# A change to a kernel

A Trainium2 kernel in raw Bass for eight cores. Each change is traced through the code before it is run; then its result is given, and at the end why.

## The inputs

From the reference program:

~~~python
D_MODEL = 1024
BATCH = 1
SEQ = 512
DEPTH = 2
N_EVEN = (DEPTH + 1) // 2
N_ODD = DEPTH // 2
D_FF = 2816
MIX_WIDTH = D_MODEL
ATTN_WIDTH = MIX_WIDTH // 2
DIFF_HEADS = 4
DIFF_HEAD_DIM = ATTN_WIDTH // (2 * DIFF_HEADS)
DIFF_V_DIM = 2 * DIFF_HEAD_DIM
POOL_WIDTH = MIX_WIDTH - ATTN_WIDTH
POOL_GROUPS = 4
POOL_GROUP_DIM = POOL_WIDTH // POOL_GROUPS
POOL_WINDOWS = (2, 4, 8, 16)
EVEN_IN = 3 * ATTN_WIDTH + POOL_WIDTH
CONV_WIDTH = 3
CONV_DIM = D_MODEL
Q_BLOCK = 128
EPS = 1e-6
kernel_name = "hybrid_diffattn_pool_shortconv_macaron"
_drawn_inputs = setup_inputs
def setup_inputs(seed: int = 0) -> dict:
    key = jax.random.key(seed)
    ks = iter(jax.random.split(key, 32))
    f32 = jnp.float32
    def nrm(shape, fan_in):
        return jax.random.normal(next(ks), shape, f32) * (fan_in ** -0.5)
    def gain(shape):
        return jnp.ones(shape, f32) + 0.05 * jax.random.normal(next(ks), shape, f32)
    return {
        "x": jax.random.normal(next(ks), (BATCH, SEQ, D_MODEL), f32),
        "ffn1_norm": gain((DEPTH, D_MODEL)),
        "ffn1_w_gate": nrm((DEPTH, D_MODEL, D_FF), D_MODEL),
        "ffn1_w_up": nrm((DEPTH, D_MODEL, D_FF), D_MODEL),
        "ffn1_w_down": nrm((DEPTH, D_FF, D_MODEL), D_FF),
        "ffn2_norm": gain((DEPTH, D_MODEL)),
        "ffn2_w_gate": nrm((DEPTH, D_MODEL, D_FF), D_MODEL),
        "ffn2_w_up": nrm((DEPTH, D_MODEL, D_FF), D_MODEL),
        "ffn2_w_down": nrm((DEPTH, D_FF, D_MODEL), D_FF),
        "mix_norm": gain((DEPTH, D_MODEL)),
        "even_w_in": nrm((N_EVEN, D_MODEL, EVEN_IN), D_MODEL),
        "even_w_out": nrm((N_EVEN, MIX_WIDTH, D_MODEL), MIX_WIDTH),
        "q_gain": gain((N_EVEN, DIFF_HEAD_DIM)),
        "k_gain": gain((N_EVEN, DIFF_HEAD_DIM)),
        "subln_gain": gain((N_EVEN, DIFF_V_DIM)),
        "lambda_q1": 0.1 * jax.random.normal(next(ks), (N_EVEN, DIFF_HEAD_DIM), f32),
        "lambda_k1": 0.1 * jax.random.normal(next(ks), (N_EVEN, DIFF_HEAD_DIM), f32),
        "lambda_q2": 0.1 * jax.random.normal(next(ks), (N_EVEN, DIFF_HEAD_DIM), f32),
        "lambda_k2": 0.1 * jax.random.normal(next(ks), (N_EVEN, DIFF_HEAD_DIM), f32),
        "w_pool": nrm((N_EVEN, POOL_GROUPS, POOL_GROUP_DIM, POOL_GROUP_DIM), POOL_GROUP_DIM),
        "pool_scale": gain((N_EVEN, POOL_WIDTH)),
        "odd_w_in": nrm((N_ODD, D_MODEL, 3 * CONV_DIM), D_MODEL),
        "conv_w": nrm((N_ODD, CONV_WIDTH, CONV_DIM), CONV_WIDTH),
        "odd_w_out": nrm((N_ODD, CONV_DIM, D_MODEL), CONV_DIM),
    }
def setup_inputs(seed=0):
    import zlib
    import numpy as np
    out = dict(_drawn_inputs(seed))
    spreads = {}
    factors = {'lambda_k2': 3.644}
    for name, (base, spread) in spreads.items():
        noise = np.random.default_rng([zlib.crc32(name.encode()), seed]).standard_normal(out[name].shape)
        drawn = base * np.exp(spread * noise) if base else spread * noise
        out[name] = __import__('jax').numpy.asarray(drawn.astype(out[name].dtype))
    for name, factor in factors.items():
        out[name] = (out[name] * factor).astype(out[name].dtype)
    return out
~~~

## The kernel

This version passes the check below. Parts that the changes do not touch are left out, as marked.

~~~python
from contextlib import ExitStack
import numpy as np
from concourse import mybir
F32 = mybir.dt.float32
F32R = mybir.dt.float32r
ALU = mybir.AluOpType
ACT = mybir.ActivationFunctionType
AX_X = mybir.AxisListType.X
CORES = 8
P = 128
D = 1024
T = 512
FF = 2816
NB = D // P
TB = T // P
FT = FF // P
GROUPS = (4, 3, 3, 3, 3, 3, 3)
HEADS = 4
HD = 64
# ... lines 20 to 25 left out
OWN = T // CORES
ROWS = OWN + CONV - 1
POOL_ROWS = ROWS + max(WINDOWS) - 1
UNIT = 8 * P
CHUNK = 512
HALVES = D // CHUNK
HALF_NB = NB // 2
CHUNKS = [(c, min(CHUNK, FF - c)) for c in range(0, FF, CHUNK)]
RAW = 20
GX_SLOTS = 8
X_SLOTS = 2
EXTRA = GX_SLOTS + X_SLOTS
SPLIT = 4
MORE_SPLIT = 3
LAG = 2
# ... lines 41 to 46 stand in the diff
U_K = FFN_UNITS
U_Q = U_K + 4
U_V = U_Q + 4
U_U = U_V + 4
U_EVEN_OUT = U_U + 4
U_FFN = [U_EVEN_OUT + 8, U_EVEN_OUT + 8 + FFN_UNITS]
U_ODD = U_FFN[1] + FFN_UNITS
U_ODD_OUT = U_ODD + 24
U_FFN.append(U_ODD_OUT + 8)
ODD_ORDER = (("c", 0), ("h", 0), ("c", 1), ("h", 1), ("b", 0), ("b", 1))
ODD_END = {which: U_ODD + 4 * (i + 1) for i, which in enumerate(ODD_ORDER)}
ODD_END["c", 0] += 2
UNITS = U_FFN[2] + FFN_UNITS
FFN_GU = 2 * NB * FF // UNIT
FFN_DOWN = FFN_UNITS - FFN_GU
FIRST_EXTRA = U_U + RAW
BEFORE_X = 10
FIRST_MORE = U_EVEN_OUT + 4
# ... lines 65 to 71 stand in the diff
COL_QGAIN = COL_PSCALE + HEADS
COL_KGAIN, COL_SUB, N_COLS = COL_QGAIN + 1, COL_QGAIN + 2, COL_QGAIN + 3
TURN_NORM = (2, 3, 4, 5)
FIRST_TILES = 2
FIRST_KS = ((0, 1), (2, 3), (4, 5), (6, 7))
WARM = 14
GATE_BANKS = (0, 2)
DOWN_BANKS = (4, 5, 6, 7)
SPREAD_BANK = 7
KV_BANK, Q_BANK, STAT_BANK, U_BANK = 0, 4, 5, 7
# ... lines 82 to 89 left out
PAIR_HEADS = 2
TURN_BANKS = (4, 5)
RES_BANKS = (6, 7)
# ... lines 93 to 99 left out
def down_order(tiles):
    early = range(len(DOWN_BANKS))
    return ([(m, k) for m in early for k in range(tiles - 1)] + [(m, tiles - 1) for m in early]
            + [(m, k) for m in range(len(DOWN_BANKS), NB) for k in range(tiles)])
def stream_plan():
# ... lines 105 to 107 left out
    def rows(name, layer, k, nk, col, width=CHUNK):
        units.append([(name, layer, k + j, col, width) for j in range(nk)])
    def chunk(name, layer, col, width=CHUNK, ks=(0, NB)):
        nk = UNIT // width
        for k in range(ks[0], ks[1], nk):
            rows(name, layer, k, nk, col, width)
    def ffn(which, layer):
        gate, up, down = (f"{which}_w_{kind}" for kind in ("gate", "up", "down"))
        for ks in ((0, HALF_NB), (HALF_NB, NB)):
            chunk(gate, layer, 0, CHUNK, ks)
            chunk(up, layer, 0, CHUNK, ks)
        for col, width in CHUNKS[1:]:
# ... lines 120 to 124 left out
        for ks in order:
            for n in range(HALVES):
                chunk(name, 0, n * CHUNK, CHUNK, ks)
    for q, n in enumerate(GROUPS):
# ... lines 129 to 136 left out
        tiles = [("ffn1_w_down", 0, first + k, m * P, P) for m, k in down_order(n)]
# ... lines 138 to 145 left out
    for which, half in ODD_ORDER:
# ... lines 147 to 156 left out
def raw_slots():
    slots, uses, before = [], [], []
    last, count = {}, {}
# ... lines 160 to 170 left out
        last[slot] = u
    return slots, uses, before
def split_slots():
    slots, before, counts, last = [], [], [], {}
    count, first = 0, None
    for u in range(UNITS):
# ... lines 177 to 179 left out
        else:
            if u < FIRST_MORE:
                slot = count % SPLIT
            else:
                first = count if first is None else first
                at = (count - first) % (SPLIT + MORE_SPLIT)
# ... lines 186 to 192 left out
def build(nc, x_in, stream, params, w_pool, lambdas, mask_in, windows_in, ident_in, pairs_in, halo_in, out):
    raw_slot, raw_use, slot_before = raw_slots()
    split_slot, split_before, split_count = split_slots()
    with ExitStack() as ctx:
        def sb(name, shape, dt=F32):
            return ctx.enter_context(nc.sbuf_tensor(name, shape, dt))
        def sem(name):
            return ctx.enter_context(nc.semaphore(name))
        with ExitStack() as later:
            def second_part(name, shape, dt=F32):
                return later.enter_context(nc.sbuf_tensor(name, shape, dt))
# ... lines 204 to 206 left out
        with ExitStack() as over_x:
            values = over_x.enter_context(nc.sbuf_tensor("values", [P, TB, T], F32))
            probs = over_x.enter_context(nc.sbuf_tensor("probs", [ROWS, 2, 2, T], F32))
        x = sb("x", [P, NB, T])
        with ExitStack() as over_h:
            def attention(name, shape):
                return over_h.enter_context(nc.sbuf_tensor(name, shape, F32))
# ... lines 214 to 220 left out
        with nc.sbuf_tensor("hs", [P, FT, 2, ROWS], F32R) as hs:
            pass
        with nc.sbuf_tensor("hs_pairs", [P, FT, 2, OWN], F32R) as hs_pairs:
            pass
        with nc.sbuf_tensor("kT", [P, HEADS, T], F32) as kT:
            pass
        R = sb("R", [P, T])
        acc = sb("acc", [P, T])
        gbuf = sb("gbuf", [P, T])
        ubuf = sb("ubuf", [P, T])
        squares = sb("squares", [P, 2, T])
# ... lines 232 to 237 stand in the diff
            pass
        ys = sb("ys", [P, NB, 2, ROWS], F32R)
        g32 = sb("g32", [P, NB, ROWS])
        x_tok = sb("x_tok", [ROWS, D])
        with ExitStack() as over_tok:
            over_tok.enter_context(nc.sbuf_tensor("other_tok", [P, 3, CHUNK], F32))
            gx_own = over_tok.enter_context(nc.sbuf_tensor("gx_own", [P, NB, 2, POOL_ROWS], F32R))
        act_tok = sb("act_tok", [P, 2, CHUNK])
        hid_tok = sb("hid_tok", [P, 2, CHUNK])
        square_tok = sb("square_tok", [P, 2, CHUNK])
        u_tok = hid_tok[0:POOL_ROWS, 0, :]
        mask = act_tok[0:ROWS, 0, :]
        windows = act_tok[0:POOL_ROWS, 1, 0:HEADS * ROWS].rearrange("p (a n) -> p a n", n=ROWS)
        pairs = sb("pairs", [P, OWN])
        repeat = sb("repeat", [OWN, P])
# ... lines 253 to 270 left out
        zb = sb("zb", [P, HALVES, HALF_NB, ROWS])
        ps = ctx.enter_context(nc.psum_tensor("ps", [P, 8, T], F32))
# ... lines 273 to 294 left out
        (tok_new, tok_squared, tok_norm, xT_ps, g32_new, ghi_done, gs_ready, tok_silu,
         hid_new, hidT_ps, hs_hi, hs_ready, c_taken, z_new, b_taken, zT_ps, bT_ps, z_taken, conv_new, conv_hi,
         conv_ready, factor_ps, factor_ready, pair_gate, pair_up, pair_ps, pair_silu, pair_new, pair_hi,
         pair_ready, pair_low, step, pool_step) = (sem(n) for n in (
             "tok_new tok_squared tok_norm xT_ps g32_new ghi_done gs_ready tok_silu "
             "hid_new hidT_ps hs_hi hs_ready c_taken z_new b_taken zT_ps bT_ps z_taken conv_new conv_hi "
             "conv_ready factor_ps factor_ready pair_gate pair_up pair_ps pair_silu pair_new pair_hi "
             "pair_ready pair_low step pool_step").split())
        def raw_unit(u):
            slot = raw_slot[u]
            return raw[:, slot, :] if slot < RAW else raw_more[:, slot - RAW, :]
# ... lines 306 to 310 left out
        def splittable(u, used):
            return u < UNITS and (split_before[u] is None or split_before[u] < used)
# ... lines 313 to 315 left out
        def down_count(q, m):
            blocks = [(g, b) for g in range(q + 1) for b in range(NB) if g < q or b <= m]
            return sum(not down_last(g, b)[1] for g, b in blocks)
        def hidden_count(f, c):
            return len(CHUNKS) * f + c + 1
        def up_end(f, c):
            return U_FFN[f] + sum(2 * NB * width // UNIT for _, width in CHUNKS[:c + 1])
        def gate_end(f, c):
            return up_end(f, c) - (NB * CHUNKS[c][1] // UNIT if c else HALF_NB * CHUNK // UNIT)
        def turn_end(s, n):
            if s in (0, 3):
                return (U_EVEN_OUT, U_ODD_OUT)[s // 3] + 6 + 2 * n
            return U_FFN[{1: 0, 2: 1, 4: 2}[s]] + FFN_GU + (n + 1) * FFN_DOWN // HALVES
        def xT(n):
            return ps[:, TURN_BANKS[n], 0:HALF_NB * ROWS].rearrange("p (k n) -> p k n", n=ROWS)
        def spread(columns, width):
            return columns.unsqueeze(2).to_broadcast([P, columns.shape[1], width])
        block = ctx.enter_context(nc.Block())
        @block.sync
        def _(sp):
            def load(u):
                if slot_before[u] in WHOLE:
                    sp.wait_ge(w_used, slot_before[u] + 1)
                elif slot_before[u] is not None:
                    sp.wait_ge(lo_done, split_count[slot_before[u]])
# ... lines 341 to 344 left out
                sp.dma_start(raw_unit(u), stream[u]).then_inc(raw_in[raw_slot[u]], 16)
            def x_blocks(i):
                own = slice(X_BLOCKS[i], X_BLOCKS[i + 1])
                sp.dma_start(x[:, own, :], x_in[:, own, :]).then_inc(x_in_done[i], 16)
            sp.dma_start(raw_unit(0)[:, 0:CHUNK], stream[0, :, 0:CHUNK]).then_inc(first_half, 16)
            sp.dma_start(raw_unit(0)[:, CHUNK:], stream[0, :, CHUNK:]).then_inc(raw_in[raw_slot[0]], 16)
# ... lines 351 to 354 left out
            for dst, src in ((lam_rows[:, :, :], lambdas), (ident[:, :], ident_in), (mask, mask_in),
                             (windows, windows_in), (pool_w[:, :, :], w_pool), (halo[:, :], halo_in),
                             (pairs[:, :], pairs_in[:, 0:OWN]), (repeat[:, :], pairs_in[0:OWN, OWN:])):
                sp.dma_start(dst, src).then_inc(consts_in, 16)
            for u in range(4, UNITS):
                load(u)
            for n in range(HALVES):
                sp.wait_ge(tok_new, 2 * 4 + n + 1)
                sp.dma_start(out[:, n * CHUNK:(n + 1) * CHUNK],
                             x_tok[0:OWN, n * CHUNK:(n + 1) * CHUNK]).then_inc(stored, 16)
            sp.wait_ge(stored, 16 * HALVES)
        N_CONSTS = 8 * 16
        @block.gpsimd
        def _(pool):
# ... lines 369 to 371 left out
            for r in range(2):
# ... lines 373 to 377 left out
                for m in range(NB):
                    pool.wait_ge(sq_done, NB * r + m + 1)
                    pool.tensor_tensor(acc[:, :], acc[:, :], squares[:, m % 2, :],
                                       ALU.add).then_inc(sq_added, 1)
                    pool.wait_ge(sq_added, NB * r + m + 1)
            steps = [0]
            def then(instruction):
                steps[0] += 1
                instruction.then_inc(pool_step, 1)
                pool.wait_ge(pool_step, steps[0])
            def inverse_root(r, mean, total, count, power):
                then(pool.tensor_scalar(mean, total, 1.0 / count, EPS, ALU.mult, ALU.add))
# ... lines 390 to 392 left out
            for i in range(TB + 1):
                rows = P if i < TB else ROWS
                pool.wait_ge(qk_summed, i + 1)
                inverse_root(qk_rs[0:rows, i, :], qk_ms[0:rows, i, :], qk_ss[0:rows, i, :], HD,
                             minus_half[0:rows, :]).then_inc(qk_factors, 1)
            for i in range(HEADS // PAIR_HEADS):
                own = slice(i * PAIR_HEADS, (i + 1) * PAIR_HEADS)
                pool.wait_ge(o_summed, i + 1)
                inverse_root(o_rs[:, own], o_ms[:, own], o_ss[:, own], P,
                             minus_half[0:ROWS, 0:PAIR_HEADS]).then_inc(o_factors, 1)
            for s in range(len(TURN_NORM)):
                pool.wait_ge(tok_squared, 2 * s + 2)
                then(pool.tensor_tensor(ms1[:, :], ss[:, 0:1], ss[:, 1:2], ALU.add))
                inverse_root(R2[:, :], ms1[:, :], ms1[:, :], D, minus_half[0:ROWS, 0:1]).then_inc(tok_norm, 1)
        @block.tensor
        def _(pe):
            def wait_unit(u):
                if u in WHOLE:
# ... lines 411 to 418 stand in the diff
                pe.matmul(dst, hi, moving_lo, start=False, stop=False)
                return pe.matmul(dst, lo, moving_hi, start=False, stop=end)
            def row_product(dst, tokens_hi, tokens_lo, u, i, width, begin, end):
                hi, lo = (w[:, i * width:(i + 1) * width] for w in split_unit(u))
# ... lines 423 to 441 stand in the diff
                return u
            def row_units(bank, tokens, u, ks, n_k, width=CHUNK, rows=ROWS, first_k=0, last_k=None):
                per_unit = UNIT // width
                last_k = n_k - 1 if last_k is None else last_k
                for j, k in enumerate(range(*ks)):
                    if j % per_unit == 0:
# ... lines 448 to 454 stand in the diff
                    if j % per_unit == per_unit - 1:
                        done.then_inc(w_used, 1)
                        u += 1
                return u
            def square_sums(bank, signal):
                for tb in range(TB):
                    done = pe.matmul(ps[:, bank, tb:tb + 1], acc[:, tb * P:(tb + 1) * P], ones[:, 0:1],
                                     start=True, stop=True)
                done.then_inc(signal, 1)
            def first_tiles():
                banks = [tile_bank(t) + kind for t in range(FIRST_TILES) for kind in range(2)]
                hi, lo = split_unit(0)
                pe.wait_ge(hi_first, 1)
                pe.wait_ge(xhi_done, 1)
                for i, bank in enumerate(banks):
                    pe.matmul(ps[:, bank, :], hi[:, i * P:(i + 1) * P], gx[:, 0, 0, :], start=True, stop=False)
                pe.wait_ge(gx_ready, 1)
                for i, bank in enumerate(banks):
                    pe.matmul(ps[:, bank, :], hi[:, i * P:(i + 1) * P], gx[:, 0, 1, :], start=False, stop=False)
                pe.wait_ge(lo_first, 1)
                for i, bank in enumerate(banks):
                    pe.matmul(ps[:, bank, :], lo[:, i * P:(i + 1) * P], gx[:, 0, 0, :], start=False, stop=False)
                for u, ks in enumerate(FIRST_KS):
# ... lines 478 to 481 left out
                    for k in ks[u == 0:]:
                        pe.wait_ge(gx_ready, k + 1)
                        for i, bank in enumerate(banks):
                            done = tile_product(ps[:, bank, :], u, k % 2 * len(banks) + i,
# ... lines 486 to 498 left out
            def down(q, u0):
                tiles, per_unit = GROUPS[q], UNIT // P
                if q == 0:
                    pe.wait_ge(up_scaled, FIRST_TILES + 1)
                for i, (m, k) in enumerate(down_order(tiles)):
# ... lines 504 to 506 left out
                    if i % per_unit == 0:
                        wait_unit(u0 + i // per_unit)
# ... lines 509 to 525 left out
            def all_tokens(u0, j):
                wait_unit(u0 + j)
                ks = (2 * j, 2 * j + 1)
# ... lines 529 to 532 left out
                pe.wait_ge(gx_ready, NB + ks[1] + 1)
# ... lines 534 to 540 left out
            pe.wait_ge(up_scaled, FT)
# ... lines 542 to 556 left out
            def scores(hd):
                if hd:
                    pe.wait_ge(exp_done, hd)
                for c in range(2):
                    part = slice(c * HD, (c + 1) * HD)
# ... lines 562 to 620 left out
            def transpose_tokens(s, n):
                pe.wait_ge(tok_new, 2 * s + n + 1)
                for j in range(HALF_NB):
                    at = n * CHUNK + j * P
# ... lines 625 to 627 left out
            def first_chunks(s, u, banks, units=row_units, gs=gs):
                pe.wait_ge(g32_new if u in WHOLE else gs_ready, 2 * s + 1)
# ... lines 630 to 635 left out
                pe.wait_ge(g32_new if u in WHOLE else gs_ready, 2 * s + 2)
# ... lines 637 to 653 left out
            def ffn(f, s):
                u = first_chunks(s, U_FFN[f], (0, 1))
                for c in range(1, len(CHUNKS)):
                    if c >= 2:
                        pe.wait_ge(hid_new, hidden_count(f, c - 2))
                    width = CHUNKS[c][1]
# ... lines 660 to 662 left out
                last = len(CHUNKS) - 1
                pe.wait_ge(hs_ready, hidden_count(f, last - 2))
                u = row_units(RES_BANKS[0], hs, u, (0, 8), FT)
                transpose_hidden(f, last)
                pe.wait_ge(hs_ready, hidden_count(f, last - 1))
                u = row_units(RES_BANKS[0], hs, u, (8, 4 * last), FT)
                pe.wait_ge(hs_ready, hidden_count(f, last))
                u = row_units(RES_BANKS[0], hs, u, (4 * last, FT), FT)
                u = row_units(RES_BANKS[1], hs, u, (0, 6), FT)
                transpose_tokens(s + 1, 0)
                row_units(RES_BANKS[1], hs, u, (6, FT), FT)
            def add_pairs(c):
                pe.wait_ge(pair_up, c + 1)
                pe.wait_ge(pair_gate, c + 1)
                if c >= 2:
                    pe.wait_ge(pair_new, c - 1)
                for kind, src in enumerate((act_tok, hid_tok)):
                    for j in range(CHUNKS[c][1] // P):
                        at = kind * CHUNK // 2 + j * OWN
                        done = pe.matmul(ps[:, TURN_BANKS[c % 2], at:at + OWN], src[:, c % 2, j * P:(j + 1) * P],
                                         pairs[:, :], start=True, stop=True)
                done.then_inc(pair_ps, 1)
            def last_ffn(s):
                u = first_chunks(s, U_FFN[2], (0, 1), pair_units, gs_pairs)
                for c in range(1, len(CHUNKS)):
                    if c >= 2:
                        pe.wait_ge(pair_up, c - 1)
                        pe.wait_ge(pair_gate, c - 1)
                    width = CHUNKS[c][1]
                    u = pair_units(GATE_BANKS[c % 2], gs_pairs, u, (0, NB), NB, width)
                    add_pairs(c - 1)
                    pe.wait_ge(factor_ready, 1)
                    u = pair_units(GATE_BANKS[c % 2] + 1, gs_pairs, u, (0, NB), NB, width)
# ... lines 696 to 707 stand in the diff
                    done = pe.transpose(ps[:, OT_BANKS[i], hd * ROWS:(hd + 1) * ROWS],
                                        act_tok[0:ROWS, 0, hd * P:(hd + 1) * P], ident[0:ROWS, 0:ROWS])
                done.then_inc(oT_ps, 1)
            for i, (n, k) in enumerate(EVEN_OUT):
                if i == 0:
                    pe.wait_ge(pool_scaled, 1)
                if i == 2:
                    transpose_weights(3)
                if U_EVEN_OUT + i not in WHOLE:
# ... lines 717 to 726 left out
                row_units(RES_BANKS[n], ys, U_EVEN_OUT + i, (k, k + 2), NB, first_k=HALF_NB, last_k=HALF_NB - 1)
            ffn(0, 0)
            ffn(1, 1)
            def transpose_conv(half, bank, src, ready, done_sem):
                pe.wait_ge(ready, half + 1)
                for j in range(HALF_NB):
                    done = pe.transpose(ps[:, bank, j * ROWS:(j + 1) * ROWS],
                                        src[0:ROWS, half, j * P:(j + 1) * P], ident[0:ROWS, 0:ROWS])
# ... lines 735 to 746 left out
            transpose_conv(0, BT_BANK, square_tok, b_taken, bT_ps)
# ... lines 748 to 759 left out
        def _(act):
            rounded = [0]
            def ahead(used, before=UNITS):
                while rounded[0] < before and splittable(rounded[0], used):
                    u = rounded[0]
                    rounded[0] += 1
                    if u in WHOLE:
                        continue
                    act.wait_ge(raw_in[raw_slot[u]], 16 * (raw_use[u] + 1))
                    if split_before[u] is not None:
                        act.wait_ge(w_used, split_before[u] + 1)
                    act.activation(split_unit(u)[0], raw_unit(u), ACT.Copy).then_inc(hi_done, 1)
            def gain(norm, m):
                return cols[:, NB * norm + m:NB * norm + m + 1]
            def first_gx(m):
                if m in X_BLOCKS:
                    act.wait_ge(x_in_done[X_BLOCKS.index(m)], 16)
                act.activation(gx[:, m, 0, :], x[:, m, :], ACT.Copy, scale=gain(0, m)).then_inc(xhi_done, 1)
# ... lines 778 to 786 left out
            act.activation(split_unit(0)[0][:, 0:CHUNK], raw_unit(0)[:, 0:CHUNK], ACT.Copy).then_inc(hi_first, 1)
# ... lines 788 to 790 left out
            act.activation(split_unit(0)[0][:, CHUNK:], raw_unit(0)[:, CHUNK:], ACT.Copy).then_inc(hi_done, 1)
# ... lines 792 to 803 left out
            def hidden(t, slot, u):
                ahead(tile_end(t, u, 1))
                act.wait_ge(gate_scaled, t + 1)
                act.activation(gbuf[:, :], gbuf[:, :], ACT.Silu).then_inc(silu_done, 1)
                ahead(tile_end(t, u, 2))
                act.wait_ge(h_new, t + 1)
                act.activation(h[:, slot, 0, :], ubuf[:, :], ACT.Copy).then_inc(hhi_done, 1)
# ... lines 811 to 823 left out
            act.activation(gx_own[:, :, :, :].rearrange("p k a n -> p (k a) n"),
                           gx[:, :, :, 0:POOL_ROWS].rearrange("p k a n -> p (k a) n"),
                           ACT.Copy).then_inc(gx_own_ready, 1)
# ... lines 827 to 845 left out
            for n in range(HALVES):
                act.activation(x_tok[:, n * CHUNK:(n + 1) * CHUNK], ps[0:ROWS, X_OWN_BANK + n, :],
                               ACT.Copy).then_inc(x_own_ready, 1)
# ... lines 849 to 855 left out
            act.activation(qT[:, :, :], ps[:, QT_BANK, 0:HEADS * ROWS].rearrange("p (a n) -> p a n", n=ROWS),
                           ACT.Copy, scale=cols[:, COL_QGAIN:COL_QGAIN + 1]).then_inc(qT_ready, 1)
# ... lines 858 to 867 left out
            def take_weights(hd):
                act.wait_ge(wT_ps, hd + 1)
                act.activation(wT[:, hd, :, :],
                               ps[:, WT_BANKS[hd], 0:TB * ROWS].rearrange("p (a n) -> p a n", n=ROWS),
                               ACT.Copy).then_inc(wT_ready, 1)
            def take_heads(i):
                part = slice(i * PAIR_HEADS * P, (i + 1) * PAIR_HEADS * P)
# ... lines 875 to 878 left out
            def round_heads(i):
                act.wait_ge(oT_ps, i + 1)
                act.activation(ys[:, i * PAIR_HEADS:(i + 1) * PAIR_HEADS, 0, :],
                               ps[:, OT_BANKS[i], i * PAIR_HEADS * ROWS:(i + 1) * PAIR_HEADS * ROWS]
                               .rearrange("p (a n) -> p a n", n=ROWS), ACT.Copy, scale=sub_gain[:, 0:1]).then_inc(y_hi, 1)
# ... lines 884 to 906 left out
            act.activation(g32[:, 0:HEADS, :],
                           ps[:, POOL_BANK, 0:HEADS * ROWS].rearrange("p (a n) -> p a n", n=ROWS),
                           ACT.Copy).then_inc(pooled_ready, 1)
# ... lines 910 to 912 left out
            act.activation(ys[:, HEADS:NB, 0, :], g32[:, HEADS:NB, :], ACT.Copy).then_inc(pool_hi, 1)
# ... lines 914 to 920 left out
            def square_half(s, n):
                act.wait_ge(tok_new, 2 * s + n + 1)
                act.activation(square_tok[0:ROWS, n, :], x_tok[:, n * CHUNK:(n + 1) * CHUNK], ACT.Square,
                               accum_out=ss[:, n:n + 1]).then_inc(tok_squared, 1)
            def round_half(s, n):
                act.wait_ge(g32_new, 2 * s + n + 1)
                blocks = slice(n * HALF_NB, (n + 1) * HALF_NB)
                dst, rows = (gs_pairs, OWN) if s == 3 else (gs, ROWS)
                act.activation(dst[:, blocks, 0, :], g32[:, blocks, 0:rows], ACT.Copy).then_inc(ghi_done, 1)
            def turn(s, transposed, next_u):
                ahead(turn_end(s, 0) - LAG)
# ... lines 932 to 934 left out
                ahead(turn_end(s, 1) - LAG)
# ... lines 936 to 939 left out
            def take_hidden(f, c):
                act.wait_ge(hidT_ps, hidden_count(f, c))
                tiles = CHUNKS[c][1] // P
                act.activation(hs[:, 4 * c:4 * c + tiles, 0, :],
                               ps[:, TURN_BANKS[c % 2], 0:tiles * ROWS].rearrange("p (a n) -> p a n", n=ROWS),
                               ACT.Copy).then_inc(hs_hi, 1)
            def ffn(f, s):
                for c, (_, width) in enumerate(CHUNKS):
# ... lines 948 to 952 left out
                    act.activation(act_tok[0:ROWS, c % 2, 0:width], ps[0:ROWS, GATE_BANKS[c % 2], 0:width],
# ... lines 954 to 957 left out
                ahead(U_FFN[f] + FFN_GU + 4 - LAG)
                take_hidden(f, len(CHUNKS) - 1)
            def by_channel(kind, c):
                return ps[:, TURN_BANKS[c % 2], kind * CHUNK // 2:kind * CHUNK // 2 + CHUNKS[c][1] // 2]
            def last_ffn():
                def silu(c):
                    act.wait_ge(pair_ps, c + 1)
                    if c >= 2:
                        act.wait_ge(pair_new, c - 1)
                    act.activation(square_tok[:, 0, c % 2 * CHUNK // 2:c % 2 * CHUNK // 2 + CHUNKS[c][1] // 2],
                                   by_channel(0, c), ACT.Silu).then_inc(pair_silu, 1)
# ... lines 969 to 977 stand in the diff
                        ahead(end - LAG)
                        if c == 0 and kind == 0:
                            act.wait_ge(factor_ps, 1)
                            act.activation(R2_pairs[:, :], ps[:, FACTOR_BANK, 0:1], ACT.Copy).then_inc(factor_ready, 1)
                            act.wait_ge(factor_ready, 1)
                        act.wait_ge(w_used, end)
                        if c >= 2:
                            act.wait_ge(pair_ps, c - 1)
                        act.activation(dst[:, c % 2, 0:width], ps[:, GATE_BANKS[c % 2] + kind, 0:width],
                                       ACT.Copy, scale=R2_pairs[:, 0:1]).then_inc(taken, 1)
                        if c and kind == 0:
                            silu(c - 1)
                            ahead(end)
                            round_pairs(c - 1)
                down = U_FFN[2] + FFN_GU
                ahead(down + 4 - LAG)
                silu(len(CHUNKS) - 1)
# ... lines 995 to 1001 stand in the diff
                                   scale=0.5).then_inc(pair_low, 1)
            turn(0, U_EVEN_OUT + 7, U_FFN[0])
            ffn(0, 0)
            turn(1, U_FFN[0] + FFN_GU + FFN_DOWN // HALVES + 3, U_FFN[1])
            ffn(1, 1)
            turn(2, U_FFN[1] + FFN_GU + FFN_DOWN // HALVES + 3, U_ODD)
            def round_conv(half):
                act.wait_ge(conv_new, half + 1)
                act.activation(ys[:, half * HALF_NB:(half + 1) * HALF_NB, 0, 0:OWN],
                               g32[:, half * HALF_NB:(half + 1) * HALF_NB, 0:OWN], ACT.Copy).then_inc(conv_hi, 1)
            def take_c(half, end):
                ahead(end - LAG)
                act.wait_ge(w_used, end)
                act.wait_ge(tok_norm, 3)
                act.activation(act_tok[0:ROWS, half, :], ps[0:ROWS, ODD_BANKS[half][0], :], ACT.Copy,
                               scale=R2[:, 0:1]).then_inc(c_taken, 1)
            def take_b(half, end):
                ahead(end - LAG)
                act.wait_ge(w_used, end)
                act.activation(square_tok[0:ROWS, half, :], ps[0:ROWS, ODD_BANKS[half][2], :], ACT.Copy,
                               scale=R2[:, 0:1]).then_inc(b_taken, 1)
            def take_z(half):
                zT = ps[:, ZT_BANK, 0:HALF_NB * ROWS].rearrange("p (k n) -> p k n", n=ROWS)
                act.wait_ge(zT_ps, half + 1)
                act.activation(zb[:, half, :, CONV - 1:], zT[:, :, 0:OWN], ACT.Copy)
                act.activation(zb[:, half, :, 0:CONV - 1], zT[:, :, OWN:ROWS], ACT.Copy,
# ... lines 1028 to 1040 left out
            turn(3, U_ODD_OUT + 7, U_FFN[2])
            last_ffn()
        @block.vector
        def _(dve):
            steps = [0]
            def then(instruction):
                steps[0] += 1
                instruction.then_inc(step, 1)
                dve.wait_ge(step, steps[0])
            rest = [0]
            def ahead(used, before=UNITS):
                while rest[0] < before and splittable(rest[0], used):
                    rest_of_unit()
            def rest_of_unit():
                u = rest[0]
                rest[0] += 1
                if u not in WHOLE:
                    hi, lo = split_unit(u)
                    dve.wait_ge(hi_done, split_count[u])
                    dve.tensor_tensor(lo, raw_unit(u), hi, ALU.subtract).then_inc(lo_done, 1)
            def lead(end):
                ahead(end - LAG, end + LEAD)
            def rest_of_gx(r, m):
                dve.wait_ge(xhi_done, NB * r + m + 1)
                dve.scalar_tensor_tensor(gx[:, m, 1, :], x[:, m, :], cols[:, NB * r + m:NB * r + m + 1],
                                         gx[:, m, 0, :], ALU.mult, ALU.subtract).then_inc(gx_ready, 1)
# ... lines 1067 to 1086 left out
            dve.tensor_scalar(ms4[:, :], ps[:, SPREAD_BANK, 0:TB], 1.0 / D, EPS, ALU.mult,
                              ALU.add).then_inc(norm_ms, 1)
            ahead(2)
            dve.wait_ge(norm_root, 1)
            dve.tensor_tensor(gbuf[:, :].rearrange("p (a n) -> p a n", n=P),
                              ident[:, :].unsqueeze(1).to_broadcast([P, TB, P]),
                              Rc[:, :].unsqueeze(2).to_broadcast([P, TB, P]), ALU.mult).then_inc(norm_diagonal, 1)
# ... lines 1094 to 1096 left out
            def hidden(t, slot, u):
                bank = tile_bank(t)
                ahead(tile_end(t, u, 1) - LAG)
                dve.wait_ge(w_used, tile_end(t, u, 1))
                dve.tensor_tensor(gbuf[:, :], ps[:, bank, :], R[:, :], ALU.mult).then_inc(gate_scaled, 1)
                ahead(tile_end(t, u, 2) - LAG)
                dve.wait_ge(w_used, tile_end(t, u, 2))
                if t:
                    dve.wait_ge(h_ready, t)
                dve.tensor_tensor(ubuf[:, :], ps[:, bank + 1, :], R[:, :], ALU.mult).then_inc(up_scaled, 1)
                dve.wait_ge(up_scaled, t + 1)
                dve.wait_ge(silu_done, t + 1)
                dve.tensor_tensor(ubuf[:, :], ubuf[:, :], gbuf[:, :], ALU.mult).then_inc(h_new, 1)
                dve.wait_ge(h_new, t + 1)
                dve.wait_ge(hhi_done, t + 1)
                dve.tensor_tensor(h[:, slot, 1, :], ubuf[:, :], h[:, slot, 0, :],
                                  ALU.subtract).then_inc(h_ready, 1)
            for q, tiles in enumerate(GROUPS):
                for t in range(tiles):
                    hidden(sum(GROUPS[:q]) + t, t, U_GU[q] + 2 * t)
                for m in range(NB):
# ... lines 1118 to 1123 left out
                    dve.scalar_tensor_tensor(x[:, m, :], ps[:, DOWN_BANKS[(NB * q + m) % len(DOWN_BANKS)], :], 0.5,
                                             x[:, m, :], ALU.mult, ALU.add).then_inc(x_new, 1)
# ... lines 1126 to 1130 left out
            dve.tensor_scalar(ms4[:, :], ps[:, STAT_BANK, 0:TB], 1.0 / D, EPS, ALU.mult,
                              ALU.add).then_inc(rc_ms, 1)
# ... lines 1133 to 1138 left out
            def norm_qk(i, rows):
                by_head = qk_tok[0:rows, i, :].rearrange("p (a n) -> p a n", n=HD)
                dve.wait_ge(qk_factors, i + 1)
                dve.tensor_tensor(by_head, by_head,
                                  qk_rs[0:rows, i, :].unsqueeze(2).to_broadcast([rows, 2 * HEADS, HD]),
                                  ALU.mult).then_inc(qk_normed, 1)
# ... lines 1145 to 1158 left out
            def row_maxima(hd):
# ... lines 1160 to 1163 left out
                dve.tensor_scalar(nbias[:, hd % 2, :], mx[:, hd % 2, :], -HD ** -0.5, None,
                                  ALU.mult).then_inc(bias_ready, 1)
            def combine(hd):
# ... lines 1167 to 1171 left out
                dve.scalar_tensor_tensor(probs[:, hd % 2, 0, :], probs[:, hd % 2, 0, :], rec[:, hd % 2, 0:1],
                                         probs[:, hd % 2, 1, :], ALU.mult, ALU.add).then_inc(probs_ready, 1)
            def sum_heads(i):
                part = slice(i * PAIR_HEADS * P, (i + 1) * PAIR_HEADS * P)
# ... lines 1176 to 1179 left out
            def norm_heads(i):
                part = slice(i * PAIR_HEADS * P, (i + 1) * PAIR_HEADS * P)
                by_head = act_tok[0:ROWS, 0, part].rearrange("p (a n) -> p a n", n=P)
                dve.wait_ge(o_factors, i + 1)
                dve.tensor_tensor(by_head, by_head, o_rs[:, i * PAIR_HEADS:(i + 1) * PAIR_HEADS].unsqueeze(2)
                                  .to_broadcast([ROWS, PAIR_HEADS, P]), ALU.mult).then_inc(o_normed, 1)
            def rest_of_heads(i):
                own = slice(i * PAIR_HEADS, (i + 1) * PAIR_HEADS)
                dve.wait_ge(y_hi, i + 1)
                dve.scalar_tensor_tensor(ys[:, own, 1, :],
                                         ps[:, OT_BANKS[i], i * PAIR_HEADS * ROWS:(i + 1) * PAIR_HEADS * ROWS]
                                         .rearrange("p (a n) -> p a n", n=ROWS), sub_gain[:, 0:1],
                                         ys[:, own, 0, :], ALU.mult, ALU.subtract).then_inc(y_ready, 1)
# ... lines 1193 to 1208 left out
            dve.tensor_tensor(g32[:, HEADS:NB, :],
                              ps[:, POOL_BANK, 0:HEADS * ROWS].rearrange("p (a n) -> p a n", n=ROWS),
                              spread(cols[:, COL_PSCALE:COL_PSCALE + HEADS], ROWS), ALU.mult).then_inc(pool_scaled, 1)
# ... lines 1212 to 1226 left out
            def residual(s, n, coefficient):
                lead(turn_end(s, n))
                dve.wait_ge(w_used, turn_end(s, n))
                if s == 0:
                    dve.wait_ge(x_own_ready, 2)
                half = slice(n * CHUNK, (n + 1) * CHUNK)
                dve.scalar_tensor_tensor(x_tok[:, half], ps[0:ROWS, RES_BANKS[n], :], coefficient, x_tok[:, half],
                                         ALU.mult, ALU.add).then_inc(tok_new, 1)
            def split_half(s, n):
                blocks = slice(n * HALF_NB, (n + 1) * HALF_NB)
                at = NB * TURN_NORM[s] + n * HALF_NB
                dve.wait_ge(xT_ps, 2 * s + n + 1)
                dve.tensor_tensor(g32[:, blocks, :], xT(n), spread(cols[:, at:at + HALF_NB], ROWS),
                                  ALU.mult).then_inc(g32_new, 1)
                dve.wait_ge(g32_new, 2 * s + n + 1)
                dve.wait_ge(ghi_done, 2 * s + n + 1)
                dst, rows = (gs_pairs, OWN) if s == 3 else (gs, ROWS)
                dve.tensor_tensor(dst[:, blocks, 1, :], g32[:, blocks, 0:rows], dst[:, blocks, 0, :],
# ... lines 1245 to 1253 left out
            def split_hidden(f, c):
                tiles = CHUNKS[c][1] // P
                dve.wait_ge(hs_hi, hidden_count(f, c))
                dve.tensor_tensor(hs[:, 4 * c:4 * c + tiles, 1, :],
                                  ps[:, TURN_BANKS[c % 2], 0:tiles * ROWS].rearrange("p (a n) -> p a n", n=ROWS),
                                  hs[:, 4 * c:4 * c + tiles, 0, :], ALU.subtract).then_inc(hs_ready, 1)
            def ffn(f, s):
                dve.wait_ge(tok_norm, s + 1)
                for c, (_, width) in enumerate(CHUNKS):
# ... lines 1263 to 1268 left out
                    dve.wait_ge(tok_silu, count)
                    if count > 2:
                        dve.wait_ge(hidT_ps, count - 2)
                    dve.scalar_tensor_tensor(hid_tok[0:ROWS, c % 2, 0:width],
                                             ps[0:ROWS, GATE_BANKS[c % 2] + 1, 0:width], R2[:, 0:1],
                                             act_tok[0:ROWS, c % 2, 0:width], ALU.mult,
                                             ALU.mult).then_inc(hid_new, 1)
                ahead(U_FFN[f] + FFN_GU + 4 - LAG)
                split_hidden(f, len(CHUNKS) - 1)
# ... lines 1278 to 1294 stand in the diff
                    end = gate_end(2, c + 1) + PAIR_LEAD if c + 1 < len(CHUNKS) else down + LAST_LEAD
                    ahead(UNITS, end)
# ... lines 1297 to 1311 stand in the diff
            ffn(1, 1)
            turn(2, U_FFN[1] + FFN_GU + FFN_DOWN // HALVES + 3, U_ODD, 0.5)
            def gate_h(half, end):
                lead(end)
                dve.wait_ge(w_used, end)
                dve.wait_ge(tok_norm, 3)
                dve.wait_ge(c_taken, half + 1)
                dve.scalar_tensor_tensor(hid_tok[0:ROWS, half, :], ps[0:ROWS, ODD_BANKS[half][1], :], R2[:, 0:1],
                                         act_tok[0:ROWS, half, :], ALU.mult, ALU.mult).then_inc(z_new, 1)
            def convolve(half):
                total = g32[:, half * HALF_NB:(half + 1) * HALF_NB, 0:OWN]
                def tap(j):
                    at = COL_CONV + NB * j + half * HALF_NB
                    return spread(cols[:, at:at + HALF_NB], OWN)
                def conv_term(j):
                    return squares[:, j - 1, 0:HALF_NB * OWN].rearrange("p (k n) -> p k n", n=OWN)
                dve.wait_ge(z_taken, half + 1)
                for j in range(CONV):
                    term = conv_term(j) if j else total
                    done = dve.tensor_tensor(term, zb[:, half, :, j:j + OWN], tap(j), ALU.mult)
                then(done)
                for j in range(1, CONV):
                    then(dve.tensor_tensor(total, total, conv_term(j), ALU.add))
            def gate_conv(half):
                bT = ps[:, BT_BANK, 0:HALF_NB * ROWS].rearrange("p (k n) -> p k n", n=ROWS)
                blocks = slice(half * HALF_NB, (half + 1) * HALF_NB)
                dve.wait_ge(bT_ps, half + 1)
                dve.tensor_tensor(g32[:, blocks, 0:OWN], g32[:, blocks, 0:OWN], bT[:, :, 0:OWN],
                                  ALU.mult).then_inc(conv_new, 1)
                dve.wait_ge(conv_new, half + 1)
                dve.wait_ge(conv_hi, half + 1)
                dve.tensor_tensor(ys[:, blocks, 1, 0:OWN], g32[:, blocks, 0:OWN], ys[:, blocks, 0, 0:OWN],
# ... lines 1344 to 1361 left out
def lay_out(w):
    w = {name: np.asarray(a) for name, a in w.items()}
    stream = np.empty((UNITS, P, UNIT), np.float32)
    for u, blocks in enumerate(stream_plan()):
        at = 0
        for name, layer, k, col, width in blocks:
# ... lines 1368 to 1371 left out
    rows = [g.reshape(NB, P) for g in gains]
    rows += [w["conv_w"][0].reshape(CONV * NB, P), w["pool_scale"][0].reshape(HEADS, P)]
    rows += [np.tile(w[name][0], 2)[None] for name in ("q_gain", "k_gain")] + [w["subln_gain"]]
# ... lines 1375 to 1385 left out
    for core in range(CORES):
# ... lines 1387 to 1397 left out
        tokens = w["x"][0][order]
# ... lines 1399 to 1414 left out
~~~

## The check

Each version is built for the chip and then run in the instruction-level simulator with its race detector on. The run must end, and the outputs must be finite and agree with the reference within bounds. A version can fail by a data race, a semaphore race, a deadlock, NaN or inf, wrong values, a read of memory that it has not written, or a refusal by the build. The simulator fills memory that was never written with NaN and refuses most reads of bytes that still belong to an earlier tile.

## Change 1, to the kernel above

~~~diff
--- before.py
+++ after.py
@@ -41,6 +41,7 @@
 LEAD = 3
 PAIR_LEAD = 5
 LAST_LEAD = 7
+LAST_AHEAD = 6
 FFN_UNITS = 3 * D * FF // (P * UNIT)
 U_GU = [3 * sum(GROUPS[:q]) for q in range(len(GROUPS))]
 U_DOWN = [u + 2 * tiles for u, tiles in zip(U_GU, GROUPS)]
@@ -65,7 +66,10 @@
 MORE_OVER_H = 2
 WHOLE = {U_EVEN_OUT, U_EVEN_OUT + 1, U_FFN[0], U_FFN[0] + 4}
 WHOLE |= {U_ODD + u for u in (9, 14)} | {U_ODD_OUT + u for u in (1, 5)}
-WHOLE |= {U_FFN[2] + u for u in (1, 3, 4, 9, 17, 25, 33)}
+WHOLE |= {U_FFN[2] + u for u in (1, 3, 4, 6)}
+WHOLE |= {U_FFN[2] + u for u in range(2 * NB // 2, FFN_GU - 4) if u % 4 in (1, 2)}
+WHOLE |= {UNITS - FFN_DOWN + u for u in range(1, FFN_DOWN // HALVES, 2)}
+WHOLE |= {UNITS - u for u in range(2, FFN_DOWN // HALVES, 2)} | {UNITS - 1}
 N_NORMS = 6
 COL_CONV = N_NORMS * NB
 COL_PSCALE = COL_CONV + CONV * NB
@@ -232,6 +236,8 @@
         with nc.sbuf_tensor("gs_pairs", [P, NB, 2, OWN], F32R) as gs_pairs:
             pass
         with nc.sbuf_tensor("wT", [P, HEADS, TB, ROWS], F32) as wT:
+            pass
+        with nc.sbuf_tensor("hid32", [P, FT, OWN], F32) as hid32:
             pass
         gs = sb("gs", [P, NB, 2, ROWS], F32R)
         with nc.sbuf_tensor("pool_w", [P, HEADS, P], F32) as pool_w:
@@ -411,8 +417,9 @@
                     pe.wait_ge(raw_in[raw_slot[u]], 16 * (raw_use[u] + 1))
                 else:
                     pe.wait_ge(lo_done, split_count[u])
-            def whole_product(dst, k, rows, u, i, width, begin, end):
-                return pe.matmul(dst, g32[:, k, 0:rows], raw_unit(u)[:, i * width:(i + 1) * width], start=begin, stop=end)
+            def whole_product(dst, tokens, u, i, width, begin, end, closed=False):
+                return pe.matmul(dst, tokens, raw_unit(u)[:, i * width:(i + 1) * width], start=begin, stop=end,
+                                 skip_group_check=closed)
             def tile_product(dst, u, i, moving_hi, moving_lo, begin, end):
                 hi, lo = (w[:, i * P:(i + 1) * P] for w in split_unit(u))
                 pe.matmul(dst, hi, moving_hi, start=begin, stop=False)
@@ -423,19 +430,21 @@
                 pe.matmul(dst, tokens_hi, hi, start=begin, stop=False)
                 pe.matmul(dst, tokens_hi, lo, start=False, stop=False)
                 return pe.matmul(dst, tokens_lo, hi, start=False, stop=end)
-            def pair_units(bank, tokens, u, ks, n_k, width=CHUNK):
+            def pair_units(bank, tokens, u, ks, n_k, width=CHUNK, whole=g32, last_k=None):
                 per_unit = UNIT // width
+                last_k = n_k - 1 if last_k is None else last_k
                 dst = ps[:, bank, 0:width]
                 for j, k in enumerate(range(*ks)):
                     if j % per_unit == 0:
                         wait_unit(u)
                     if u in WHOLE:
-                        done = whole_product(ps[0:OWN, bank, 0:width], k, OWN, u, j % per_unit, width, False, False)
+                        done = whole_product(ps[0:OWN, bank, 0:width], whole[:, k, 0:OWN], u, j % per_unit, width,
+                                             False, False, k > last_k)
                     else:
                         hi, lo = (w[:, j % per_unit * width:(j % per_unit + 1) * width] for w in split_unit(u))
                         both = tokens[:, k, :, :].rearrange("p a n -> p (a n)")
                         pe.matmul(dst, both, hi, start=k == 0, stop=False)
-                        done = pe.matmul(dst, both, lo, start=False, stop=k == n_k - 1)
+                        done = pe.matmul(dst, both, lo, start=False, stop=k == last_k)
                     if j % per_unit == per_unit - 1:
                         done.then_inc(w_used, 1)
                         u += 1
@@ -448,7 +457,7 @@
                         wait_unit(u)
                     dst, begin, end = ps[0:rows, bank, 0:width], k == first_k, k == last_k
                     if u in WHOLE:
-                        done = whole_product(dst, k, rows, u, j % per_unit, width, begin, end)
+                        done = whole_product(dst, g32[:, k, 0:rows], u, j % per_unit, width, begin, end)
                     else:
                         done = row_product(dst, tokens[:, k, 0, 0:rows], tokens[:, k, 1, 0:rows], u, j % per_unit,
                                            width, begin, end)
@@ -696,12 +705,12 @@
                 last = len(CHUNKS) - 1
                 for c in range(last):
                     pe.wait_ge(pair_ready, c + 1)
-                    u = pair_units(RES_BANKS[0], hs_pairs, u, (4 * c, 4 * c + 4), FT)
+                    u = pair_units(RES_BANKS[0], hs_pairs, u, (4 * c, 4 * c + 4), FT, whole=hid32)
                     if c == 1:
                         add_pairs(last)
                 pe.wait_ge(pair_ready, last + 1)
-                u = pair_units(RES_BANKS[0], hs_pairs, u, (4 * last, FT), FT)
-                pair_units(RES_BANKS[1], hs_pairs, u, (0, FT), FT)
+                u = pair_units(RES_BANKS[0], hs_pairs, u, (4 * last, FT), FT, whole=hid32)
+                pair_units(RES_BANKS[1], hs_pairs, u, (0, FT), FT, whole=hid32, last_k=FT - 5)
             def transpose_heads(i):
                 pe.wait_ge(o_normed, i + 1)
                 for hd in range(i * PAIR_HEADS, (i + 1) * PAIR_HEADS):
@@ -969,9 +978,8 @@
                 def round_pairs(c):
                     tiles = CHUNKS[c][1] // P
                     act.wait_ge(pair_new, c + 1)
-                    act.activation(hs_pairs[:, 4 * c:4 * c + tiles, 0, :],
-                                   square_tok[:, 1, c % 2 * CHUNK // 2:c % 2 * CHUNK // 2 + CHUNKS[c][1] // 2]
-                                   .rearrange("p (a n) -> p a n", n=OWN), ACT.Copy).then_inc(pair_hi, 1)
+                    act.activation(hs_pairs[:, 4 * c:4 * c + tiles, 0, :], hid32[:, 4 * c:4 * c + tiles, :],
+                                   ACT.Copy).then_inc(pair_hi, 1)
                 for c, (_, width) in enumerate(CHUNKS):
                     for kind, (end, dst, taken) in enumerate(((gate_end(2, c), act_tok, pair_gate),
                                                               (up_end(2, c), hid_tok, pair_up))):
@@ -995,7 +1003,7 @@
                 ahead(down + 4)
                 round_pairs(len(CHUNKS) - 1)
                 for n in range(HALVES):
-                    end = turn_end(4, n)
+                    end = turn_end(4, n) - 2 * n
                     ahead(end - LAG)
                     act.wait_ge(w_used, end)
                     act.activation(act_tok[0:OWN, n, :], ps[OWN:2 * OWN, RES_BANKS[n], :], ACT.Copy,
@@ -1278,17 +1286,19 @@
             def last_ffn():
                 def multiply(c):
                     part = slice(c % 2 * CHUNK // 2, c % 2 * CHUNK // 2 + CHUNKS[c][1] // 2)
+                    tiles = CHUNKS[c][1] // P
                     dve.wait_ge(pair_silu, c + 1)
-                    dve.tensor_tensor(square_tok[:, 1, part],
-                                      ps[:, TURN_BANKS[c % 2], CHUNK // 2:CHUNK // 2 + CHUNKS[c][1] // 2],
-                                      square_tok[:, 0, part], ALU.mult).then_inc(pair_new, 1)
+                    dve.tensor_tensor(hid32[:, 4 * c:4 * c + tiles, :],
+                                      ps[:, TURN_BANKS[c % 2], CHUNK // 2:CHUNK // 2 + CHUNKS[c][1] // 2]
+                                      .rearrange("p (a n) -> p a n", n=OWN),
+                                      square_tok[:, 0, part].rearrange("p (a n) -> p a n", n=OWN),
+                                      ALU.mult).then_inc(pair_new, 1)
                 def rest_of_pairs(c):
-                    part = slice(c % 2 * CHUNK // 2, c % 2 * CHUNK // 2 + CHUNKS[c][1] // 2)
                     tiles = CHUNKS[c][1] // P
                     dve.wait_ge(pair_new, c + 1)
                     dve.wait_ge(pair_hi, c + 1)
                     dve.tensor_tensor(hs_pairs[:, 4 * c:4 * c + tiles, 1, :],
-                                      square_tok[:, 1, part].rearrange("p (a n) -> p a n", n=OWN),
+                                      hid32[:, 4 * c:4 * c + tiles, :],
                                       hs_pairs[:, 4 * c:4 * c + tiles, 0, :], ALU.subtract).then_inc(pair_ready, 1)
                 down = U_FFN[2] + FFN_GU
                 for c in range(len(CHUNKS)):
@@ -1297,15 +1307,14 @@
                     multiply(c)
                     ahead(UNITS, end + 2)
                     rest_of_pairs(c)
-                ahead(UNITS)
                 for n in range(HALVES):
                     half = slice(n * CHUNK, (n + 1) * CHUNK)
+                    ahead(UNITS, turn_end(4, n) + LAST_AHEAD)
+                    dve.wait_ge(pair_low, n + 1)
+                    then(dve.tensor_tensor(x_tok[0:OWN, half], x_tok[0:OWN, half], act_tok[0:OWN, n, :], ALU.add))
                     dve.wait_ge(w_used, turn_end(4, n))
-                    then(dve.scalar_tensor_tensor(x_tok[0:OWN, half], ps[0:OWN, RES_BANKS[n], :], 0.5,
-                                                  x_tok[0:OWN, half], ALU.mult, ALU.add))
-                    dve.wait_ge(pair_low, n + 1)
-                    dve.tensor_tensor(x_tok[0:OWN, half], x_tok[0:OWN, half], act_tok[0:OWN, n, :],
-                                      ALU.add).then_inc(tok_new, 1)
+                    dve.scalar_tensor_tensor(x_tok[0:OWN, half], ps[0:OWN, RES_BANKS[n], :], 0.5, x_tok[0:OWN, half],
+                                             ALU.mult, ALU.add).then_inc(tok_new, 1)
             turn(0, U_EVEN_OUT + 7, U_FFN[0], 1.0)
             ffn(0, 0)
             turn(1, U_FFN[0] + FFN_GU + FFN_DOWN // HALVES + 3, U_FFN[1], 0.5)
~~~

### Trace

**Step 1. The diff, hunk by hunk.**
- `LAST_AHEAD = 6` is new and limits how far DVE splits ahead in the last loop.
- `WHOLE` gains many units of `U_FFN[2]`, both gate/up and down.
- `hid32`, [P, 22, 64] F32, is a new SBUF name in a `with ...: pass` between `wT` and `gs`.
- `whole_product` takes its tokens as an argument, plus `closed`, which sets `skip_group_check`.
- `pair_units` gains `whole=g32` and `last_k`; `row_units` passes `g32[:, k, 0:rows]`.
- The last down product uses `whole=hid32`, and the second half has `last_k=FT - 5`.
- ACT `round_pairs` reads `hid32` where it read `square_tok[:, 1]`.
- The ACT output loop waits for `turn_end(4, n) - 2 * n`.
- DVE `multiply` writes `hid32`; `rest_of_pairs` reads it.
- The DVE output loop adds the low part first and the PSUM part second, with a bounded `ahead`.

**Step 2. Which units are whole.** FFN_UNITS = 3·1024·2816/131072 = 66, FFN_GU = 44, FFN_DOWN = 22. The first line gives 1, 3, 4, 6. The second is range(8, 40) with u%4 in (1, 2): 9, 10, 13, 14, ..., 37, 38. Down units counted from 0 are 1, 3, 5, 7, 9, then 20, 18, 16, 14, 12, and 21.

Do the groups still open and close on split units? Chunk 0 opens gate with unit 0 and up with unit 2, and closes them with 5 and 7, all split. Chunk 1 has gate 8..11 and up 12..15; only the middle two of each are whole, so k=0 (8, 12) and k=7 (11, 15) are split. Chunk 5, width 256, has units 40..43, none whole. Down half 0 has units 0..10: opened by 0, closed by 10. Half 1 has 11..21: opened by 11, and the last split unit is 19 with k = 16, 17. `last_k` = 22 - 5 = 17 agrees.

**Step 3. The tail of half 1.** Units 20 and 21 hold k = 18..21, so `k > last_k` sets `closed`. They write `ps[0:OWN, bank, ...]` with `start=False`. The Trainium skill's PSUM page says that a matmul without `first_mm` adds where the bit is set, and that `last_mm` has no observable effect; k=0 set the bits, so the sum continues.

ACT reads `ps[OWN:2 * OWN, RES_BANKS[n], :]` once `w_used` reaches `turn_end(4, 1) - 2`, that is after unit 19. Can PE be writing the bank then? It writes partitions 0..63 while ACT reads 64..127, which are different quadrants; the same page permits this. Whole units add nothing to rows 64..127, so the low half is complete there.

**Step 4. The DVE output loop.** DVE adds `act_tok[0:OWN, n, :]` after `pair_low >= n + 1`, with `then` ordering it before the PSUM add, which waits `w_used >= turn_end(4, n)`. The last `tok_new` increment moves to the second instruction.

For n = 0, does `ahead(UNITS, turn_end(4, 0) + 6)` split enough for ACT to get `pair_low`? Half 0 ends at down unit 11, and the limit goes six units past it. For n = 1 the limit exceeds UNITS, so `min` by `before=UNITS` covers all. In n = 0, DVE's wait on `w_used` reaches only to the end of half 0, and the `ahead` before it has split that far. This order closes without a cycle.

**Step 5. Where `hid32` lives.** The lines are
`with nc.sbuf_tensor("gs_pairs", [P, NB, 2, OWN], F32R) as gs_pairs: pass`, then `wT`, then `hid32`, each freed at once, then `gs = sb("gs", ...)`. Every one of the four is taken from the same free state, so each starts at the byte after `squares`.

`gs_pairs` is 8·2·64·4 = 4096 bytes, 512 per k. `hid32` is 22·64·4 = 5632 bytes, 256 per tile. `gs` is 8·2·66·4 = 4224, so the remaining 1408 bytes of `hid32` run into `ys` (`pool_w`, which shares `ys`'s start, is an earlier phase's operand). Total space does not grow, since `gs` and `ys` follow.

The question is whether `gs_pairs` is dead when `hid32` is first written.

**Step 6. First trip of the writer.** DVE `multiply(0)` writes `hid32[:, 0:4, :]`, bytes 0..1023 of the region. Those are `gs_pairs` k = 0 and 1, hi and lo. Its wait is `dve.wait_ge(pair_silu, c + 1)`, value 1.

ACT `silu(0)` runs in loop c = 1, kind 0, after `act.wait_ge(w_used, end)` with end = `gate_end(2, 1)`, and after `pair_ps >= 1`. PE's `add_pairs(0)` raises `pair_ps` between gate 1 and up 1. Thus `multiply(0)` is released with nothing known of PE beyond gate unit 11 and `add_pairs(0)`.

**Step 7. The readers.** PE next runs `pair_units(GATE_BANKS[c % 2] + 1, gs_pairs, u, (0, NB), NB, width)` for c = 1. Unit 12 is split, so it reads `both = tokens[:, k, :, :]` for k = 0 and 1: the bytes that `multiply(0)` writes. Chunk 2 reads them again with unit 16.

Does some wait hold PE or DVE apart? Before chunk 2, PE waits `pair_up >= 1` and `pair_gate >= 1`, both raised by ACT from PSUM copies of chunk 0; neither follows from `multiply`. `pair_new` is first waited for in `add_pairs(2)` with value 1. DVE's `ahead(UNITS, end)` waits on `hi_done`, which does not mean that PE has read `gs_pairs`; its length is limited by slot reuse, and the slots' left-out lines are not needed, because no PE read of unit 16 is a condition of `multiply(0)` in any printed line. The write and the reads of units 12 and 16 are not ordered by a printed wait.

**Step 8. A middle and a last trip.** In loop c = 3, `add_pairs(2)` has waited for `pair_new >= 1`, so up chunk 3 (unit 28, split, k = 0, 1) reads those bytes after the overwrite: silu·up values in place of normalised tokens. By chunk 5, units 40..43 are all split and read all eight k, while `multiply(1)`, `(2)` and `(3)` have covered bytes 1024..4095. The values are therefore wrong as well. Before the change the product lived in `square_tok[:, 1, part]`, which does not touch `gs_pairs`.

**Step 9. The remaining places.** `hs_pairs` lies over `R`...`squares`, away from `hid32`. `hid32` tiles 16..21 reach into `ys`, whose last PE reader is the odd output product, finished before `turn(3, ...)` can complete. The F32 operands of `whole_product` are both F32, as with `g32`. PE reads `hid32` after `pair_ready`, which follows `pair_new`.

**Step 10. Weighing.** The overlap of `hid32` with the live `gs_pairs` is the finding. It yields an unordered write against PE reads first, in chunks 1 and 2, and corrupted sums later. The race detector meets the unordered pair before the outputs are compared, so a data race is expected, with wrong values as the alternative label. The PSUM tail of half 1 looked risky but closes on quadrants.

Verdict before the run: it fails with a data race (chance of passing: 4 in 100).

### Result

The version read memory that it had not written, or went out of bounds.

~~~text
RuntimeError: Attempt to read data for sbuf tensor gs_pairs (id: 27) accessed memory that's potentially conflicting with
  - hid32 (line 240, 
~~~

## Trying a fix

Step 7 found this fault. The message's `gs_pairs` (id 27) is the operand PE still reads in up units 12 and 16; `hid32` (line 240) is what `multiply(0)` has written over it. `hid32` needs dead bytes: `ys` with `zb` behind it, 4224 + 2112, holds its 5632.

~~~diff
--- before.py
+++ after.py
@@ -238,10 +238,11 @@
         with nc.sbuf_tensor("wT", [P, HEADS, TB, ROWS], F32) as wT:
             pass
-        with nc.sbuf_tensor("hid32", [P, FT, OWN], F32) as hid32:
-            pass
         gs = sb("gs", [P, NB, 2, ROWS], F32R)
         with nc.sbuf_tensor("pool_w", [P, HEADS, P], F32) as pool_w:
             pass
+        with nc.sbuf_tensor("hid32", [P, FT, OWN], F32) as hid32:
+            pass
         ys = sb("ys", [P, NB, 2, ROWS], F32R)
+        zb = sb("zb", [P, HALVES, HALF_NB, ROWS])
         g32 = sb("g32", [P, NB, ROWS])
         x_tok = sb("x_tok", [ROWS, D])
@@ -275,5 +276,4 @@
         lam_pair = sb("lam_pair", [ROWS, 2])
         sub_gain = sb("sub_gain", [P, 1])
-        zb = sb("zb", [P, HALVES, HALF_NB, ROWS])
         ps = ctx.enter_context(nc.psum_tensor("ps", [P, 8, T], F32))
         raw_in = [sem(f"raw_in{i}") for i in range(RAW + EXTRA)]
~~~

`gs_pairs` ends inside `gs`, so `hid32` no longer meets it, and its end stays 704 bytes short of `g32`. The last readers of `ys` and `zb` precede the second residual of `turn(3, ...)`, which waits for `w_used`. Moving `zb` adds no bytes, unless a left-out tensor shares its old place. A second risk is the early read of the half 1 PSUM bank, which the first fault hid. A pass is more likely than not. Chance of passing: 77 in 100.

The patched version passed the check.

The run confirms that, with `hid32` over `ys` and `zb`, the check is content, the early read of the half 1 bank included; the patched version was not run on a chip. The forecast calls both 12 and 16 up units; unit 12 is an up unit of chunk 1 and unit 16 is a gate unit of chunk 2. The message does not say which unit's read was refused. The patch cures the fault, adds no wait and gives up no part of the change. That nothing left out shared the old place of `zb` was left open in the forecast; the run shows only that no harm came of the move in the check.

## Why change 1 failed

The message reports a refused read: bytes written through `hid32` were read through `gs_pairs`. The check's text lists the read of bytes that still belong to an earlier tile beside the data race, and it does not ask whether the read is ordered. Before the change the products lay in `square_tok[:, 1, part]`, which shares no byte with `gs_pairs`, so no wait between the two was needed. A chip would be harmed: by the code, later gate and up products use hidden values as tokens (not run).

The trace in hindsight. Steps 5 to 8 reached the overlap; step 10 chose the wrong label. It says "The race detector meets the unordered pair before the outputs are compared" and sets only wrong values beside it. The read check was never weighed, though the check's text names it. Step 8 held the deciding fact: unit 28 "reads those bytes after the overwrite", ordered by `pair_new >= 1`. No race is needed for such a read.

Step 7 missed that unit 20, the up product of loop c = 2, is already ordered after the write: `add_pairs(1)` before it waits for `pair_up` at 2, and ACT raises that only after `round_pairs(0)` has waited for `pair_new` at 1. Whether units 12 and 16 are read after the write depends on timing. Step 7 is also wrong that slot reuse limits the length of `ahead(UNITS, end)`: with `used` equal to `UNITS` the test in `splittable` always holds for a real unit, and `before`, here `end`, stops the loop.

Step 4 is wrong in two details: nothing takes a `min` by `before=UNITS`. For n = 1 the limit is 66 + 6 units past `U_FFN[2]`, and `u < UNITS` in `splittable` stops the loop. Step 4 also says that the last `tok_new` increment moves to the second instruction; it was on the second before, and only the operation there changed.

Step 9 holds, more exactly: in the failing version `gs` ends at byte 4224, so tile 16 (bytes 4096 to 4351) straddles into `ys`, and 17 to 21 lie within it. None of this changes the cause.

To carry over. When a buffer is moved onto bytes another tensor shares, find the last read of that tensor and compare it with the first write of the new one. If a printed wait puts a read after the write, weigh the refused read beside a race.
